# A change to a kernel

A Trainium2 kernel in raw Bass. Each change is traced through the code before it is run; then its result is given, and at the end why.

## The inputs

From the reference program:

~~~python
D_MODEL = 1024
BATCH = 1
SEQ = 256
DEPTH = 2
N_A_LAYERS = DEPTH // 2
N_B_LAYERS = DEPTH - N_A_LAYERS
POOL_WINDOWS = (2, 4, 8, 16)
N_POOL_GROUPS = len(POOL_WINDOWS)
POOL_GROUP = D_MODEL // N_POOL_GROUPS
N_HEADS = 16
QK_NOPE_DIM = 128
QK_ROPE_DIM = 64
QK_DIM = QK_NOPE_DIM + QK_ROPE_DIM
V_DIM = 128
Q_LORA_RANK = 256
KV_LORA_RANK = 128
ROPE_THETA = 10000.0
Q_BLOCK = 128
D_FF = 2816
RMS_EPS = 1e-6
N_EVEN = (DEPTH + 1) // 2
N_ODD = DEPTH // 2
N_NORMS = 6
D_FF_2 = ((8 * D_MODEL // 3 + 127) // 128) * 128
FFN_RES = 0.5
SB_HEADS = 8
SB_HEAD_DIM = 64
SB_WIDTH = SB_HEADS * SB_HEAD_DIM
SB_BLOCK = 128
CONV_CH = D_MODEL // 2
CONV_WIDTH = 31
EVEN_IN = 3 * SB_WIDTH + 2 * CONV_CH
EVEN_OUT = SB_WIDTH + CONV_CH
GLA_HEADS = 4
GLA_KEY = D_MODEL // 2
GLA_VAL = D_MODEL
GLA_DK = GLA_KEY // GLA_HEADS
GLA_DV = GLA_VAL // GLA_HEADS
GATE_RANK = 16
GATE_TAU = 16.0
GLA_CHUNK = 64
ODD_IN = 2 * GLA_KEY + 2 * GLA_VAL + GATE_RANK
NORM_EPS = 1e-6
def setup_inputs(seed=0):
    out = dict(first_inputs(seed))
    for name, value in second_inputs(seed + 1).items():
        if name != "x":
            out[name + "_2"] = value
    return out
def setup_inputs(seed=0):
    import zlib
    import numpy as np
    out = dict(_drawn_inputs(seed))
    spreads = {}
    factors = {'ffn_pre_norm': 2.786,
     'ffn_post_norm': 3.488,
     'kv_in_norm': 7.073,
     'ckv_norm': 7.119,
     'q_lora_norm': 8.0,
     'conv_ln_b_2': 3.471,
     'gla_b_gate_2': 8.0}
    for name, (base, spread) in spreads.items():
        noise = np.random.default_rng([zlib.crc32(name.encode()), seed]).standard_normal(out[name].shape)
        drawn = base * np.exp(spread * noise) if base else spread * noise
        out[name] = __import__('jax').numpy.asarray(drawn.astype(out[name].dtype))
    for name, factor in factors.items():
        out[name] = (out[name] * factor).astype(out[name].dtype)
    return out
~~~

## The kernel

This version passes the check below. Parts that the changes do not touch are left out, as marked.

~~~python
import concourse.bass as bass
from concourse import mybir
from contextlib import ExitStack
P = 128
TOKENS, D, F = 256, 1024, 2816
TT = TOKENS // P
KD = D // P
# ... lines 8 to 13 stand in the diff
LEVELS = 7
EPS = 1e-6
QK_SCALE = float(NOPE + ROPE) ** -0.5
STAGES = (("ffn", 0), ("pool", 0), ("ffn", 1), ("kv", 0), ("ffn", 2), ("mla", 0), ("ffn", 3), ("final", 0),
          ("ffn", 4), ("hyb", 0), ("ffn", 5), ("ffn", 6), ("gla", 0), ("ffn", 7))
A_TILES = {"ffn": NF, "pool": 1, "kv": 2, "mla": 13, "final": 0, "hyb": 14, "gla": 16}
B_TILES = {"ffn": NF, "mla": 4, "gla": 1}
PRE_GAINS = ("ffn0", "pool", "ffn1", "kv", "ffn2", "mla", "ffn3", "ffn4", "hyb", "ffn5", "ffn6", "gla", "ffn7")
COL = {name: KD * i for i, name in enumerate(PRE_GAINS)}
_at = KD * len(PRE_GAINS)
for _name, _n in (("ones", KD), ("ckv", 1), ("q_lora", 2), ("ln_g", 4), ("ln_b", 4), ("conv_b", 4),
                  ("conv_w", 4 * CONV_W), ("bias_row", 1)):
    COL[_name] = _at
    _at += _n
NCOL = _at
ROW_USERS = ("pool", "final", "ffn4", "hyb", "ffn5", "ffn6", "gla", "ffn7")
def stage_plan(stages):
    plan, at = [], dict(a=0, b=0, update=0, norm=0, square=0, xt=0, ffn=0, row=0, y=0, scaled=0, deferred=0)
    for kind, i in stages:
        name = kind + str(i) if kind == "ffn" else kind
        second = kind in ("hyb", "gla") or (kind == "ffn" and i >= 4)
        reuse = bool(plan) and plan[-1]["kind"] == "kv"
        late = kind == "ffn" and not reuse
        s = dict(at, kind=kind, i=i, name=name, second=second, reuse=reuse, late=late)
        pre = 0 if reuse else 2
        mid = {"kv": 2, "mla": 2, "hyb": 2, "gla": 8}.get(kind, 0)
        s["norm_mid"] = at["norm"] + pre
        s["norm_post"] = s["norm_mid"] + mid
        s["square_mid"] = at["square"] + pre * (1 if late else 2)
        s["square_post"] = s["square_mid"] + mid
        plan.append(s)
        at["a"] += A_TILES[kind]
        at["b"] += B_TILES.get(kind, 0)
        at["norm"] += pre + mid + (2 if second else 0)
        at["square"] = s["square_post"] + (4 if second else 0)
        at["xt"] += kind != "final"
        at["ffn"] += kind == "ffn"
        at["row"] += name in ROW_USERS
        at["update"] += kind != "kv"
# ... lines 53 to 56 left out
def build(nc, wa, wb, x, cols_in, rows_in, ident_in, trig_in, pool_in, penal_in, sb_in, gla_in, gate_in,
# ... lines 58 to 64 left out
    with ctx:
        def sb(name, shape, dt=f32):
            return ctx.enter_context(nc.sbuf_tensor(name, shape, dt))
        def sem(name):
            return ctx.enter_context(nc.semaphore(name))
# ... lines 70 to 73 left out
        hiB = [sb(f"hiB{i}", [P, 1024], f32r) for i in range(2)]
        loB = [sb(f"loB{i}", [P, 1024], f32r) for i in range(2)]
# ... lines 76 to 89 left out
        minus_half = sb("minus_half", [P, 1])
        flag = sb("flag", [P, 2])
        act_warm = sb("act_warm", [P, 1])
        ckvh = sb("ckvh", [P, TOKENS], f32r)
        ckvl = sb("ckvl", [P, TOKENS], f32r)
# ... lines 95 to 100 left out
        X = ctx.enter_context(nc.psum_tensor("X", [P, 4, 512], f32))
        Y = ctx.enter_context(nc.psum_tensor("Y", [P, 4, 512], f32))
        def y_tile(t):
            return Y[:, 2 * t:2 * t + 2, :].rearrange("p a b -> p (a b)")
# ... lines 105 to 135 left out
        m_v = rg.take(2, 2, 512)
        m_rot = rg.take(2, 2, TOKENS)
        m_p = rg.take(2, 384)
# ... lines 139 to 185 left out
        a_hi, a_lo, a_free = sem("a_hi"), sem("a_lo"), sem("a_free")
        b_hi, b_lo, b_free = sem("b_hi"), sem("b_lo"), sem("b_free")
# ... lines 188 to 191 left out
        ms_done, eps_done, rstd_done = sem("ms_done"), sem("eps_done"), sem("rstd_done")
# ... lines 193 to 200 left out
        k_rope_done = sem("k_rope_done")
        cq_psum, cqs_done, cq_t, cq_hi, cq_lo = (sem(n) for n in ("cq_psum", "cqs_done", "cq_t", "cq_hi", "cq_lo"))
        mproj_psum, mproj_free = sem("mproj_psum"), [sem("mproj_free0"), sem("mproj_free1")]
# ... lines 204 to 228 left out
        def wait_y(engine, s, t, half=1):
            engine.wait_ge(y_part, 4 * s["y"] + 2 * t + half + 1)
        def wait_h(engine, s, t, half=1):
# ... lines 232 to 237 left out
        def _(sp):
# ... lines 239 to 242 left out
            def load_B(n, p, first=False):
                if not first:
                    sp.wait_ge(b_lo, n - 1)
# ... lines 246 to 282 left out
        def _(pool):
            nc.gpsimd.memset(minus_half[:, :], -0.5).then_inc(half_set, 1)
            nc.gpsimd.memset(flag[:, 0:1], 0.0).then_inc(a_free, 2)
            nc.gpsimd.memset(flag[:, 1:2], 0.0).then_inc(b_free, 2)
# ... lines 287 to 301 left out
            for s in plan:
                def powers(lo, hi):
                    if hi > lo:
                        for n in range(lo, hi):
                            pool.wait_ge(eps_done, n + 1)
                            nc.gpsimd.tensor_tensor(rstd[:, n:n + 1], ms_eps[:, n:n + 1], minus_half[:, :],
                                                    ALU.pow).then_inc(rstd_done, 1)
                before_mixer = {"ffn1": ("mla",), "final": ("hyb",), "ffn5": ("gla",)}.get(s["name"], ())
                powers(s["norm"], s["norm_mid"])
# ... lines 311 to 326 left out
                powers(s["norm_mid"], s["norm_post"])
                if s["second"]:
                    powers(s["norm_post"], s["norm_post"] + 2)
                if s["name"] in ROW_USERS:
                    r = ROW_USERS.index(s["name"])
                    if r + 2 < len(ROW_USERS):
                        pending.append(r + 2)
        @block.scalar
        def _(act):
            def split_A(n, p):
# ... lines 337 to 339 left out
                act.wait_ge(a_free, n + 1)
                nc.scalar.activation(hiA[p][:, :], rawA[p][:, :], ACT.Copy).then_inc(a_hi, 1)
            def split_B(n, p):
                act.wait_ge(b_loaded[p], loads(n, p))
                act.wait_ge(b_free, n + 1)
                nc.scalar.activation(hiB[p][:, :], rawB[p][:, :], ACT.Copy).then_inc(b_hi, 1)
            def mean_square(n, src, junk, scale, part=0):
                nc.scalar.activation(junk, src, ACT.Square, scale=scale,
                                     accum_out=ms[:, n, part:part + 1]).then_inc(ms_done, 1)
            def norm_in(s):
                if not s["reuse"]:
                    for t in range(TT):
                        for half in range(2):
                            wait_h(act, s, t, half)
                            mean_square(s["norm"] + t, h[:, t, HALF[half]], Y[:, 2 * t + half, :], D ** -0.5, half)
            def xt_hi(s, gain):
                for k in range(KD):
                    act.wait_ge(xt_psum, 4 * s["xt"] + k // 2 + 1)
                    nc.scalar.activation(xh[:, k, :], x_pair(k), ACT.Copy,
                                         scale=cols[:, COL[gain] + k:COL[gain] + k + 1]).then_inc(xh_done, 1)
            def norm_out(s):
                for t in range(TT):
                    for half in range(2):
# ... lines 363 to 366 left out
                        mean_square(s["norm_post"] + t, Y[:, 2 * t + half, :], junk, D ** -0.5, half)
            def ffn(s):
# ... lines 369 to 371 left out
                if s["late"]:
                    for t in range(TT):
                        mean_square(s["norm"] + t, h[:, t, :], xs[:, t, :], D ** -0.5)
                nc.scalar.activation(act_warm[:, :], minus_half[:, :], ACT.Silu)
                def step(f, p, first=False, last=False):
                    split_B(b + f, (b + p) % 2)
                    if first and s["late"]:
                        act.wait_ge(root_psum, s["deferred"] + 1)
                        nc.scalar.activation(root, Y[:, 0, 0:TOKENS], ACT.Copy).then_inc(root_done, 1)
                    if s["late"]:
                        act.wait_ge(gate_scaled, NF * s["deferred"] + 1 + f)
                        nc.scalar.activation(act_s[:, p, :], act_s[:, p, :], ACT.Silu).then_inc(silu_done, 1)
                    else:
                        act.wait_ge(gate_psum, e + 1 + f)
                        nc.scalar.activation(act_s[:, p, :], X[:, 2 * p, 0:TOKENS], ACT.Silu).then_inc(silu_done, 1)
                    act.wait_ge(prod_done, e + 1 + f)
                    nc.scalar.activation(act_hh[:, p, :], act_h[:, p, :], ACT.Copy).then_inc(prod_hi, 1)
                    if not last:
                        split_A(a + 2 + f, (a + p) % 2)
                step(0, 0, first=True)
                step(1, 1)
                with act.Fori(1, NF // 2 - 1) as j:
                    step(2 * j, 0)
                    step(2 * j + 1, 1)
                step(NF - 2, 0)
                step(NF - 1, 1, last=True)
                if s["second"]:
                    norm_out(s)
            def pooling(s):
                norm_in(s)
                xt_hi(s, "pool")
                split_A(s["a"] + 1, (s["a"] + 1) % 2)
            def latent(s):
                norm_in(s)
                xt_hi(s, "kv")
                split_A(s["a"] + 1, (s["a"] + 1) % 2)
                for t in range(TT):
                    act.wait_ge(kv_psum, t + 1)
                    mean_square(s["norm_mid"] + t, Y[:, t, 0:P], X[:, t, 0:P], P ** -0.5)
                act.wait_ge(ckv_t, 1)
                nc.scalar.activation(ckvh[:, :], X[:, 2, 0:TOKENS], ACT.Copy,
                                     scale=cols[:, COL["ckv"]:COL["ckv"] + 1]).then_inc(ckv_hi, 1)
                split_A(s["a"] + 2, (s["a"] + 2) % 2)
            def mla(s):
                a, b = s["a"], s["b"]
                norm_in(s)
                xt_hi(s, "mla")
                split_A(a + 1, (a + 1) % 2)
                split_B(b, b % 2)
                for t in range(TT):
                    act.wait_ge(cq_psum, t + 1)
                    mean_square(s["norm_mid"] + t, Y[:, t, 0:2 * P], X[:, t, 0:2 * P], (2 * P) ** -0.5)
                for k in range(2):
                    act.wait_ge(cq_t, k + 1)
# ... lines 426 to 439 stand in the diff
                def exps(i):
                    act.wait_ge(mmax_done, i + 1)
                    if i >= 2:
                        act.wait_ge(mp_t, i - 1)
                    for t in range(TT):
                        c0, c1 = (0, P) if t == 0 else (P, 384)
                        nc.scalar.activation(m_p[:, i % 2, c0:c1], X[:, 2 + i % 2, c0:c1], ACT.Exp,
                                             bias=m_nmax[:, i, t:t + 1], scale=QK_SCALE,
                                             accum_out=m_sum[:, i, t:t + 1]).then_inc(mexp_done, 1)
                def copy_pt(i):
                    act.wait_ge(mp_t, i + 1)
                    if i >= 2:
                        act.wait_ge(mo_psum, i - 1)
                    nc.scalar.activation(m_pt[:, i % 2, :], Y[:, i % 2, 0:384], ACT.Copy).then_inc(mpt_done, 1)
# ... lines 454 to 459 stand in the diff
                        out_hi(i - 2)
                    if 1 <= i <= HEADS:
# ... lines 462 to 470 stand in the diff
                norm_in(s)
                xt_hi(s, "hyb")
                for c in range(CONV_TILES):
                    split_A(a + 1 + c, (a + 1 + c) % 2)
                    act.wait_ge(sg_psum, c + 1)
                    if c >= 2:
                        act.wait_ge(sgated, c - 1)
                    nc.scalar.activation(s_sig[:, c % 2, :], X[:, c, TOKENS:512], ACT.Sigmoid).then_inc(ssig_done, 1)
                for p in range(SB_PAIRS):
                    split_A(a + 5 + p, (a + 5 + p) % 2)
                    act.wait_ge(sqk_psum, p + 1)
                    nc.scalar.activation(s_qk[:, p, 0:TOKENS], X[:, p, 0:TOKENS], ACT.Copy, scale=0.125)
                    nc.scalar.activation(s_qk[:, p, TOKENS:512], X[:, p, TOKENS:512], ACT.Copy).then_inc(sqk_done, 1)
                split_A(a + 9, (a + 9) % 2)
                split_A(a + 10, (a + 10) % 2)
                for t in range(TT):
                    act.wait_ge(sv_psum, t + 1)
                    nc.scalar.activation(s_v[:, t, :], Y[:, t, :], ACT.Copy).then_inc(sv_done, 1)
                def log_parts(i):
                    act.wait_ge(sz_psum, i + 1)
                    z = X[:, i % 2, 0:384]
                    if i >= 2:
                        act.wait_ge(ssp_done, i - 1)
                    nc.scalar.activation(s_abs[:, i % 2, :], z, ACT.Abs).then_inc(s_chain, 1)
                    act.wait_ge(s_chain, 2 * i + 1)
                    nc.scalar.activation(s_exp[:, i % 2, :], s_abs[:, i % 2, :], ACT.Exp, scale=-1.0
                                         ).then_inc(s_chain, 1)
                    act.wait_ge(s_chain, 2 * i + 2)
                    nc.scalar.activation(s_ln[:, i % 2, :], s_exp[:, i % 2, :], ACT.Ln, bias=1.0
                                         ).then_inc(sln_done, 1)
                def weights(i):
                    act.wait_ge(sr_psum, i + 1)
                    if i >= 2:
                        act.wait_ge(so_psum, i - 1)
                    nc.scalar.activation(s_w[:, i % 2, :], X[:, 2 + i % 2, 0:384], ACT.Exp).then_inc(sw_done, 1)
                def pair_hi(p):
                    act.wait_ge(so_psum, 2 * p + 2)
                    nc.scalar.activation(xh[:, p, :], Y[:, 2 + p % 2, 0:TOKENS], ACT.Copy).then_inc(cat_hi, 1)
# ... lines 509 to 523 left out
                for c in range(CONV_TILES):
                    act.wait_ge(scs_done, c + 1)
                    nc.scalar.activation(xh[:, 4 + c, :], s_cs[:, c, :], ACT.Copy).then_inc(cat_hi, 1)
# ... lines 527 to 529 left out
            def gla(s):
# ... lines 531 to 534 left out
                for i in range(GLA_HEADS):
                    split_A(a + 1 + i, (a + 1 + i) % 2)
                    act.wait_ge(gqk_psum, i + 1)
                    nc.scalar.activation(g_qk[:, i, 0:TOKENS], X[:, i, 0:TOKENS], ACT.Copy, scale=float(P) ** -0.5)
                    nc.scalar.activation(g_qk[:, i, TOKENS:512], X[:, i, TOKENS:512], ACT.Copy).then_inc(gqk_done, 1)
# ... lines 540 to 543 left out
                for t in range(TT):
# ... lines 545 to 548 left out
                    nc.scalar.activation(g_exp[:, sl], g_abs[:, sl], ACT.Exp, scale=-1.0).then_inc(g_chain, 1)
# ... lines 550 to 552 left out
                for u in range(8):
# ... lines 554 to 558 left out
                    nc.scalar.activation(g_e.rearrange("p a b -> p (a b)"), x_tile(0), ACT.Exp).then_inc(gexp_done, 1)
                    if u < 6:
                        split_A(a + 7 + u, (a + 7 + u) % 2)
                    if u == 1:
                        for t in range(TT):
                            act.wait_ge(gv_psum, t + 1)
                            nc.scalar.activation(g_v[:, t, :], y_tile(t), ACT.Copy).then_inc(gv_done, 1)
                    if u % 2 == 1:
                        act.wait_ge(gcross_psum, u // 2 + 1)
                        nc.scalar.activation(g_cross[:, u // 2, :], X[:, 0, 0:P], ACT.Copy).then_inc(gcross_done, 1)
# ... lines 569 to 571 left out
                for t in range(TT):
                    for i in range(GLA_HEADS):
                        act.wait_ge(go_psum, 4 * t + i // 2 * 2 + 2)
                        mean_square(s["norm_mid"] + 4 * t + i, y_tile(t)[:, GLA_DV * i:GLA_DV * (i + 1)],
                                    (g_sm if t == 0 else g_e)[:, 2 * i:2 * i + 2, :]
                                    .rearrange("p a b -> p (a b)"), GLA_DV ** -0.5)
                for k in range(KD):
                    act.wait_ge(gcat_psum, k // 2 + 1)
                    nc.scalar.activation(xh[:, k, :], x_pair(k), ACT.Copy).then_inc(cat_hi, 1)
# ... lines 581 to 592 left out
        def _(dve):
# ... lines 594 to 605 left out
            def split_B(n, p):
                dve.wait_ge(b_hi, n + 1)
                nc.vector.tensor_tensor(loB[p][:, :], rawB[p][:, :], hiB[p][:, :].bitcast(f32),
                                        ALU.subtract).then_inc(b_lo, 1)
# ... lines 610 to 633 left out
            def update(s, factor):
                gain = wait_row(s) if s["second"] else None
                for t in range(TT):
                    n = s["norm_post"] + t
                    for half in range(2):
                        cut = HALF[half]
                        y = Y[:, 2 * t + half, :]
# ... lines 641 to 693 left out
            def pooling(s):
# ... lines 695 to 698 left out
                for t in range(TT):
                    for half in range(2):
                        cut = HALF[half]
                        wait_y(dve, s, t, half)
                        link(nc.vector.tensor_tensor(xs[:, t, cut], Y[:, 2 * t + half, :], gain[:, cut], ALU.mult))
# ... lines 704 to 716 left out
                nc.vector.tensor_tensor(tmp[:, 0, :], straight, trig[:, 0, :], ALU.mult).then_inc(vec_chain, 1)
                nc.vector.tensor_tensor(tmp[:, 1, :], swapped, trig[:, 1, :], ALU.mult).then_inc(vec_chain, 1)
                dve.wait_ge(vec_chain, chain[0])
                nc.vector.tensor_tensor(out_ap, tmp[:, 0, :], tmp[:, 1, :], ALU.add).then_inc(done, 1)
            def latent(s):
                norm_in(s)
                xt_lo(s, "kv")
                split_A(s["a"] + 1, (s["a"] + 1) % 2)
                for t in range(TT):
                    n = s["norm_mid"] + t
                    add_eps(n, s["square_mid"] + t + 1, halves=False)
                    dve.wait_ge(rstd_done, n + 1)
                    nc.vector.tensor_scalar(kv_s[:, t, :], Y[:, t, 0:P], rstd[:, n:n + 1], None, ALU.mult
                                            ).then_inc(kvs_done, 1)
                dve.wait_ge(phase_loaded["mla"], 32)
                dve.wait_ge(kv_psum, 3)
                rotate(k_rope[:, :], Y[:, 2, 0:TOKENS], Y[:, 3, 0:TOKENS], kv_rot, k_rope_done)
                dve.wait_ge(ckv_hi, 1)
                nc.vector.scalar_tensor_tensor(ckvl[:, :], X[:, 2, 0:TOKENS], cols[:, COL["ckv"]:COL["ckv"] + 1],
                                               ckvh[:, :].bitcast(f32), ALU.mult, ALU.subtract).then_inc(ckv_lo, 1)
                split_A(s["a"] + 2, (s["a"] + 2) % 2)
            def mla(s):
                a, b = s["a"], s["b"]
                norm_in(s)
                xt_lo(s, "mla")
                split_A(a + 1, (a + 1) % 2)
                split_B(b, b % 2)
                for t in range(TT):
                    n = s["norm_mid"] + t
                    add_eps(n, s["square_mid"] + t + 1, halves=False)
                    dve.wait_ge(rstd_done, n + 1)
                    nc.vector.tensor_scalar(cq_s[:, t, :], Y[:, t, 0:2 * P], rstd[:, n:n + 1], None, ALU.mult
                                            ).then_inc(cqs_done, 1)
                for k in range(2):
                    dve.wait_ge(cq_hi, k + 1)
                    nc.vector.scalar_tensor_tensor(cql[:, k, :], X[:, 2 + k, 0:TOKENS],
                                                   cols[:, COL["q_lora"] + k:COL["q_lora"] + k + 1],
                                                   cqh[:, k, :].bitcast(f32), ALU.mult, ALU.subtract
# ... lines 755 to 762 stand in the diff
                def maxima(i):
                    dve.wait_ge(mscore_psum, i + 1)
                    chain[0] += 2
                    nc.vector.reduce_max(m_max[:, i, 0:1], X[:, 2 + i % 2, 0:P], AX.X).then_inc(vec_chain, 1)
                    nc.vector.reduce_max(m_max[:, i, 1:2], X[:, 2 + i % 2, P:384], AX.X).then_inc(vec_chain, 1)
                    dve.wait_ge(vec_chain, chain[0])
                    nc.vector.tensor_scalar(m_nmax[:, i, :], m_max[:, i, :], -QK_SCALE, None, ALU.mult
                                            ).then_inc(mmax_done, 1)
                def normalise(i):
                    dve.wait_ge(mexp_done, 2 * i + 2)
                    link(nc.vector.reciprocal(m_rsum[:, i, :], m_sum[:, i, :]))
                    for t in range(TT):
                        c0, c1 = (0, P) if t == 0 else (P, 384)
                        nc.vector.tensor_scalar(m_p[:, i % 2, c0:c1], m_p[:, i % 2, c0:c1], m_rsum[:, i, t:t + 1],
                                                None, ALU.mult).then_inc(mp_done, 1)
                def out_lo(i):
# ... lines 779 to 784 stand in the diff
                        maxima(i)
                    if i >= 2:
# ... lines 787 to 795 stand in the diff
                a = s["a"]
                norm_in(s)
                link(nc.vector.memset(s_pad[:, :, 0:CONV_W - 1], 0.0))
                xt_lo(s, "hyb")
                for c in range(CONV_TILES):
                    split_A(a + 1 + c, (a + 1 + c) % 2)
                    dve.wait_ge(ssig_done, c + 1)
                    nc.vector.tensor_tensor(s_pad[:, c, CONV_W - 1:], X[:, c, 0:TOKENS], s_sig[:, c % 2, :],
                                            ALU.mult).then_inc(sgated, 1)
                dve.wait_ge(sgated, CONV_TILES)
                taps = [(j, c) for j in range(CONV_W) for c in range(CONV_TILES)]
                done = [0]
                def conv(n):
                    for j, c in taps[done[0]:done[0] + n]:
                        w = cols[:, COL["conv_w"] + CONV_W * c + j:COL["conv_w"] + CONV_W * c + j + 1]
                        src = s_pad[:, c, j:j + TOKENS]
                        if j == 0:
                            ins = nc.vector.tensor_scalar(s_acc[:, c, :], src, w,
                                                          cols[:, COL["conv_b"] + c:COL["conv_b"] + c + 1],
                                                          ALU.mult, ALU.add)
                        else:
                            dve.wait_ge(conv_done, done[0] + 1 - CONV_TILES)
                            ins = nc.vector.scalar_tensor_tensor(s_acc[:, c, :], src, w, s_acc[:, c, :],
                                                                 ALU.mult, ALU.add)
                        ins.then_inc(conv_done, 1)
                        done[0] += 1
                for p in range(6):
                    split_A(a + 5 + p, (a + 5 + p) % 2)
                    conv(9)
                def softplus(i):
                    dve.wait_ge(sln_done, i + 1)
                    z = X[:, i % 2, 0:384]
                    if i >= 2:
                        dve.wait_ge(sr_psum, i - 1)
                    link(nc.vector.scalar_tensor_tensor(s_sp[:, i % 2, :], z, 0.0, s_ln[:, i % 2, :],
                                                        ALU.max, ALU.add))
                    nc.vector.tensor_tensor(s_spm[:, i % 2, :], s_sp[:, i % 2, :], s_mask, ALU.mult
                                            ).then_inc(ssp_done, 1)
                def pair_lo(p):
                    dve.wait_ge(cat_hi, p + 1)
                    nc.vector.tensor_tensor(xl[:, p, :], Y[:, 2 + p % 2, 0:TOKENS], xh[:, p, :].bitcast(f32),
# ... lines 837 to 848 left out
                for t in range(TT):
                    n = s["norm_mid"] + t
# ... lines 851 to 853 left out
                for t in range(TT):
                    n = s["norm_mid"] + t
# ... lines 856 to 869 left out
            def gla(s):
# ... lines 871 to 909 left out
                for t in range(TT):
                    for i in range(GLA_HEADS):
                        n = s["norm_mid"] + 4 * t + i
# ... lines 913 to 931 left out
        def _(pe):
            owed = []
            def say(ins):
                if owed:
                    ins.then_inc(owed.pop(0), 1)
# ... lines 937 to 943 left out
            def by_tokens(out_ap, ah, al, wh, wl, first, last):
                mm(out_ap, ah, wh, start=first, stop=False)
                mm(out_ap, ah, wl, start=False, stop=False)
                return mm(out_ap, al, wh, start=False, stop=last)
            def transposes(s, t):
                if s["reuse"] and t == 0:
                    pe.wait_ge(ckv_lo, 1)
                    pe.wait_ge(k_rope_done, 1)
# ... lines 952 to 962 left out
            def wait_x(s, k=KD - 1):
                pe.wait_ge(xl_done, KD * s["xt"] + k + 1)
# ... lines 965 to 972 left out
            def first_block(s, out_ap, other_ap, done, other_done):
# ... lines 974 to 983 left out
                owed.append(a_free)
            def row_tile(n, k0, rows, width, act_of, dst, first, last, marks=False):
                wh = bank_view(hiA[n % 2], rows, width)
                wl = bank_view(loA[n % 2], rows, width)
                for t in range(TT):
                    for half in range(width // 512):
                        for r in range(rows):
                            ah, al = act_of(k0 + r)
                            sl = slice(512 * half, 512 * half + 512)
                            ins = by_tokens(dst(t, half), ah[:, P * t:P * t + P], al[:, P * t:P * t + P],
# ... lines 994 to 996 left out
                if marks:
                    owed.append(a_free)
                else:
                    ins.then_inc(a_free, 1)
            def x_of(k):
                return xh[:, k, :], xl[:, k, :]
            def y_half(t, half):
                return Y[:, 2 * t + half, :]
            def ffn(s):
# ... lines 1006 to 1014 left out
                def gate_up(f, p, fresh=False):
# ... lines 1016 to 1019 left out
                    if fresh and s["late"]:
                        for t in range(TT):
                            n = s["norm"] + t
                            pe.wait_ge(rstd_done, n + 1)
                            ins = mm(Y[:, 0, P * t:P * t + P], rstd[:, n:n + 1].broadcast_to([P, P]), ident[:, :],
# ... lines 1025 to 1027 left out
                    owed.append(a_free)
                def down_half(p, t, half, first=False, last=False):
                    pb = (b + p) % 2
                    sl = slice(512 * half, 512 * half + 512)
                    return by_tokens(y_half(t, half), act_hh[:, p, P * t:P * t + P],
                                     act_hl[:, p, P * t:P * t + P], hiB[pb][:, sl], loB[pb][:, sl], first, last)
                def down(f, p, first=False):
                    pe.wait_ge(b_lo, b + 1 + f)
# ... lines 1036 to 1039 left out
                    ins.then_inc(b_free, 1)
# ... lines 1041 to 1052 left out
                pe.wait_ge(b_lo, b + NF - 1)
                pe.wait_ge(prod_lo, e + NF - 1)
                for half in range(2):
                    down_half(0, 0, half)
                down_half(0, 1, 0)
                pe.wait_ge(b_lo, b + NF)
                pe.wait_ge(prod_lo, e + NF)
                for half in range(2):
                    down_half(1, 0, half, last=True).then_inc(y_part, 1)
                down_half(0, 1, 1).then_inc(b_free, 1)
                for half in range(2):
                    down_half(1, 1, half, last=True).then_inc(y_part, 1)
                owed.append(b_free)
            def pooling(s):
                pe.wait_ge(phase_loaded["pool"], 16)
                for k in range(KD):
                    pe.wait_ge(xs_done, 4 * s["scaled"] + 3 + k // 4)
                    m = pool_m[:, k // 2, :]
                    mm(x_pair(k), xs[:, 0, P * k:P * k + P], m[:, 0:TOKENS], start=True, stop=False)
                    ins = mm(x_pair(k)[:, P:TOKENS], xs[:, 1, P * k:P * k + P], m[:, TOKENS:384],
                             start=False, stop=True)
                    if k % 2:
                        ins.then_inc(xt_psum, 1)
                n = s["a"]
                wait_A(n)
                wait_x(s)
                wh = bank_view(hiA[n % 2], 4, 2, 256)
                wl = bank_view(loA[n % 2], 4, 2, 256)
                for t in range(TT):
                    for g in range(4):
                        for r in range(2):
                            ah, al = x_of(2 * g + r)
                            ins = by_tokens(y_tile(t)[:, 256 * g:256 * g + 256], ah[:, P * t:P * t + P],
                                            al[:, P * t:P * t + P], wh[:, g, r, :], wl[:, g, r, :],
                                            r == 0, r == 1)
                        if g % 2:
                            ins.then_inc(y_part, 1)
                owed.append(a_free)
# ... lines 1091 to 1097 stand in the diff
                    wh = bank_view(hiA[n % 2], 4, 512)
                    wl = bank_view(loA[n % 2], 4, 512)
# ... lines 1100 to 1105 stand in the diff
                        if j == 1:
                            ins.then_inc(kv_psum, 1)
                    for q in range(2):
                        for r in range(4):
                            k = 4 * j + r
                            sl = slice(P + P * q, 2 * P + P * q)
                            ins = by_weights(Y[:, 2 + q, 0:TOKENS], wh[:, r, sl], wl[:, r, sl], k,
                                             k == 0, k == KD - 1)
                    if j == 1:
                        ins.then_inc(kv_psum, 1)
                    owed.append(a_free)
                for t in range(TT):
                    pe.wait_ge(kvs_done, t + 1)
                    ins = nc.tensor.transpose(X[:, 2, P * t:P * t + P], kv_s[:, t, :], ident[:, :])
                    if t == 0:
                        say(ins)
                ins.then_inc(ckv_t, 1)
            def mla(s):
# ... lines 1124 to 1139 stand in the diff
                        ins = nc.tensor.transpose(X[:, 2 + k, P * t:P * t + P], cq_s[:, t, P * k:P * k + P],
                                                  ident[:, :])
                        if t == 0:
# ... lines 1143 to 1187 stand in the diff
                        pe.wait_ge(mproj_free[0], 4 * g + 4)
                        pe.wait_ge(mproj_free[1], 4 * g + 4)
                    if i >= 2:
                        pe.wait_ge(mexp_done, 2 * i - 2)
                    qk, pair, r = m_qk[:, g % 2, j, :], m_qr[:, g % 2, j // 2, :], slice(64 * (j % 2), 64 * (j % 2) + 64)
                    for t in range(TT):
                        keys = P * (t + 1)
                        dst = X[:, 2 + i % 2, P * t:P * t + keys]
                        mm(dst, qk[:, P * t:P * t + P], qk[:, TOKENS:TOKENS + keys], start=True, stop=False)
                        mm(dst, pair[r, P * t:P * t + P], k_rope[r, 0:keys], start=False, stop=False)
                        ins = mm(X[:, 2 + i % 2, 2 * P * t:2 * P * t + P], ident[:, :], causal, start=False, stop=True)
                    ins.then_inc(mscore_psum, 1)
                def transpose_p(i):
                    pe.wait_ge(mp_done, 2 * i + 2)
                    if i >= 2:
                        pe.wait_ge(mpt_done, i - 1)
                    for c in range(3):
                        src = (0, P, 2 * P)[c]
                        ins = nc.tensor.transpose(Y[:, i % 2, P * c:P * c + P], m_p[:, i % 2, src:src + P], ident[:, :])
                    ins.then_inc(mp_t, 1)
                def weigh(i):
                    g, j = i // GROUP, i % GROUP
                    pe.wait_ge(mpt_done, i + 1)
                    if i >= 2:
                        pe.wait_ge(mo_lo, i - 1)
                    v = m_v[:, g % 2, :, P * j:P * j + P]
                    pt = m_pt[:, i % 2, :]
                    dst = Y[:, 2 + i % 2, 0:TOKENS]
                    mm(dst, v[:, 0, :], pt[:, 0:TOKENS], start=True, stop=False)
                    mm(dst[:, P:TOKENS], v[:, 1, :], pt[:, TOKENS:384], start=False, stop=True).then_inc(mo_psum, 1)
                projections(0)
                pe.wait_ge(phase_loaded["mla"], 32)
                for i in range(HEADS + 2):
                    if i < HEADS:
                        scores(i)
                    if i >= 2:
                        weigh(i - 2)
                    if 1 <= i <= HEADS:
# ... lines 1226 to 1233 left out
            def hyb(s):
# ... lines 1235 to 1239 left out
                for c in range(1, CONV_TILES):
# ... lines 1241 to 1243 left out
                    owed.append(a_free)
                for p in range(SB_PAIRS):
# ... lines 1246 to 1249 left out
                    owed.append(a_free)
                for j in range(2):
# ... lines 1252 to 1254 left out
                    for t in range(TT):
                        for r in range(4):
                            ah, al = x_of(4 * j + r)
                            ins = by_tokens(Y[:, t, :], ah[:, P * t:P * t + P], al[:, P * t:P * t + P],
# ... lines 1259 to 1261 left out
                    owed.append(a_free)
                pe.wait_ge(sqk_done, SB_PAIRS)
                def z_products(i, bank, alone):
                    r = slice(64 * (i % 2), 64 * (i % 2) + 64)
                    q, k = s_qk[r, i // 2, 0:TOKENS], s_qk[r, i // 2, TOKENS:512]
                    yield mm(X[:, bank, 0:TOKENS], k[:, 0:P], q, start=True, stop=alone)
                    yield mm(X[:, bank, TOKENS:384], k[:, P:TOKENS], q[:, P:TOKENS], start=True, stop=alone)
# ... lines 1269 to 1272 left out
                def rest(i):
                    bank = 2 + i % 2
                    pe.wait_ge(ssp_done, i + 1)
                    sp = s_spm[:, i % 2, :]
                    z = z_products(i, bank, False)
                    next(z)
                    mm(X[:, bank, 0:TOKENS], s_neg_tri, sp[:, 0:TOKENS], start=False, stop=False)
                    mm(X[:, bank, P:TOKENS], s_neg_ones, sp[:, TOKENS:384], start=False, stop=False)
                    mm(X[:, bank, 0:P], ident[:, :], s_pen, start=False, stop=True)
                    next(z)
                    mm(X[:, bank, TOKENS:384], s_neg_tri, sp[:, TOKENS:384], start=False, stop=False)
                    mm(X[:, bank, TOKENS:384], ident[:, :], s_pen, start=False, stop=True).then_inc(sr_psum, 1)
                def weigh(i):
# ... lines 1286 to 1289 left out
                    dst = Y[r, 2 + p % 2, 0:TOKENS]
# ... lines 1291 to 1321 left out
            def gla(s):
# ... lines 1323 to 1328 left out
                for i in range(1, GLA_HEADS):
# ... lines 1330 to 1332 left out
                    owed.append(a_free)
                pe.wait_ge(b_lo, b + 1)
                pe.wait_ge(gqk_done, 1)
                wh, wl = bank_view(hiB[b % 2], KD, P), bank_view(loB[b % 2], KD, P)
# ... lines 1337 to 1339 left out
                owed.append(b_free)
                def value_tile(n, j, mark):
                    wait_A(n)
                    wh, wl = bank_view(hiA[n % 2], 2, D), bank_view(loA[n % 2], 2, D)
                    for t in range(TT):
                        for half in range(2):
                            for r in range(2):
                                ah, al = x_of(2 * j + r)
                                sl = slice(512 * half, 512 * half + 512)
                                ins = by_tokens(y_half(t, half), ah[:, P * t:P * t + P], al[:, P * t:P * t + P],
# ... lines 1350 to 1352 left out
                    owed.append(a_free)
# ... lines 1354 to 1413 left out
def shape_constants():
# ... lines 1415 to 1430 left out
    before = (i[:, None] < i[None, :]).astype(np.float32)
# ... lines 1432 to 1435 left out
    for v in range(LEVELS):
# ... lines 1437 to 1441 left out
        level.append(m / 16.0)
        mask.append((mid[:, None] == mid[None, :]) & ~upper[:, None] & upper[None, :])
    level += [(i[:, None] > i[None, :]) / 16.0, (i[:, None] <= i[None, :]) / 16.0]
    mask.append(np.eye(P) > 0)
    gla = np.concatenate(level + mask, 1)
    return ident, trig, pool, causal, sbc, gla.astype(np.float32)
def lay_out(w):
# ... lines 1449 to 1458 left out
    for l in range(2):
        for n in ("ffn1", "ffn2"):
            m = w[n + "_w_in_2"][l]
            ffns.append((m[:, :F], m[:, F:], w[n + "_w_out_2"][l]))
    for kind, i in STAGES:
        if kind == "ffn":
            g, u, d = ffns[i]
            wa.append(np.stack([column_tiles(g), column_tiles(u)], 2))
            wb.append(d.reshape(NF, P, D))
        if kind == "pool":
            wa.append(w["pool_w"][0].reshape(4, 2, P, 256).transpose(2, 0, 1, 3)[None])
        if kind == "kv":
# ... lines 1471 to 1473 left out
            wa.append(m.reshape(2, 4, P, 512).transpose(0, 2, 1, 3))
        if kind == "mla":
            wa.append(blocks(w["w_dq"][0], KD)[None])
            q = w["w_uq"][0].reshape(2, P, HEADS, NOPE + ROPE)
            for g in range(4):
# ... lines 1479 to 1483 left out
                wa.append(np.concatenate([nope] + rot, 1)[None])
                uk = w["w_uk"][:, GROUP * g:GROUP * (g + 1)].reshape(P, 512)
                uv = w["w_uv"][:, GROUP * g:GROUP * (g + 1)].reshape(P, 512)
                wb.append(np.concatenate([uk, uv], 1)[None])
            wa.append(w["w_o"][0].reshape(8, 2, P, D).transpose(0, 2, 1, 3))
        if kind == "hyb":
            m = w["hyb_w_in_2"][0]
            q, k, v, u, g = (m[:, 512 * n:512 * n + 512] for n in range(5))
            wa.append(np.stack([column_tiles(u), column_tiles(g)], 2))
            wa.append(np.stack([column_tiles(q), column_tiles(k)], 2))
            wa.append(v.reshape(2, 4, P, 512).transpose(0, 2, 1, 3))
            wa.append(w["hyb_w_out_2"][0].reshape(4, 2, P, D).transpose(0, 2, 1, 3))
        if kind == "gla":
            m = w["gla_w_in_2"][0]
            wa.append(np.stack([column_tiles(m[:, 0:512]), column_tiles(m[:, 512:1024])], 2))
            for n in (1024, 2048):
                wa.append(m[:, n:n + 1024].reshape(4, 2, P, D).transpose(0, 2, 1, 3))
            wa.append(w["gla_w_out_2"][0].reshape(4, 2, P, D).transpose(0, 2, 1, 3))
            lr = np.concatenate([m[:, 3072:], np.zeros((D, P - 16), m.dtype)], 1)
            wb.append(blocks(lr, KD)[None])
# ... lines 1504 to 1536 left out
~~~

## The check

Each version is built for the chip and then run in the instruction-level simulator with its race detector on. The run must end, and the outputs must be finite and agree with the reference within bounds. A version can fail by a data race, a semaphore race, a deadlock, NaN or inf, wrong values, a read of memory that it has not written, or a refusal by the build. The simulator fills memory that was never written with NaN and refuses most reads of bytes that still belong to an earlier tile.

## Change 1, to the kernel above

~~~diff
--- before.py
+++ after.py
@@ -8,6 +8,7 @@
 NF = F // P
 HEADS, ROPE, NOPE = 16, 64, 128
 GROUP = 4
+AHEAD = {3: 1, 7: 2, 11: 3, 14: 4}
 SB_PAIRS = 4
 CONV_W, CONV_TILES = 31, 4
 GLA_HEADS, GLA_DV = 4, 256
@@ -426,14 +427,15 @@
                     nc.scalar.activation(cqh[:, k, :], X[:, 2 + k, 0:TOKENS], ACT.Copy,
                                          scale=cols[:, COL["q_lora"] + k:COL["q_lora"] + k + 1]).then_inc(cq_hi, 1)
                 def projections(g):
+                    for t in range(TT):
+                        act.wait_ge(mproj_psum, 8 * g + 1 + t)
+                        nc.scalar.activation(m_v[:, g % 2, t, :], X[:, t, :], ACT.Copy
+                                             ).then_inc(mproj_free[t], 1)
                     for i in range(GROUP):
-                        act.wait_ge(mproj_psum, 8 * g + i + 1)
+                        act.wait_ge(mproj_psum, 8 * g + i + 3)
                         nc.scalar.activation(m_qk[:, g % 2, i, :], X[:, i % 2, :], ACT.Copy
                                              ).then_inc(mproj_free[i % 2], 1)
-                    for t in range(TT):
-                        act.wait_ge(mproj_psum, 8 * g + 7 + t)
-                        nc.scalar.activation(m_v[:, g % 2, t, :], X[:, t, :], ACT.Copy
-                                             ).then_inc(mproj_free[t], 1)
+                def ahead(g):
                     split_A(a + 2 + g, (a + 2 + g) % 2)
                     if g < 3:
                         split_B(b + g + 1, (b + g + 1) % 2)
@@ -454,6 +456,8 @@
                 def out_hi(i):
                     act.wait_ge(mo_psum, i + 1)
                     nc.scalar.activation(oh(i), Y[:, 2 + i % 2, 0:TOKENS], ACT.Copy).then_inc(mo_hi, 1)
+                ahead(0)
+                nc.scalar.activation(act_warm[:, :], minus_half[:, :], ACT.Exp)
                 projections(0)
                 for i in range(HEADS + 2):
                     if i >= 2:
@@ -462,9 +466,11 @@
                         copy_pt(i - 1)
                     if i < HEADS:
                         exps(i)
+                    if i in AHEAD:
+                        ahead(AHEAD[i])
                     if i < 12 and i % 4 == 1:
                         projections(i // 4 + 1)
-                for n in range(a + 6, a + 14):
+                for n in range(a + 7, a + 14):
                     split_A(n, n % 2)
             def hyb(s):
                 a = s["a"]
@@ -755,8 +761,9 @@
                                                    ).then_inc(cq_lo, 1)
                 def projections(g):
                     for p in range(2):
-                        dve.wait_ge(mproj_psum, 8 * g + 5 + p)
+                        dve.wait_ge(mproj_psum, 8 * g + 7 + p)
                         rotate(m_qr[:, g % 2, p, :], X[:, p, 0:TOKENS], X[:, p, TOKENS:512], m_rot[:, p], mproj_free[p])
+                def ahead(g):
                     split_A(a + 2 + g, (a + 2 + g) % 2)
                     if g < 3:
                         split_B(b + g + 1, (b + g + 1) % 2)
@@ -779,6 +786,7 @@
                     dve.wait_ge(mo_hi, i + 1)
                     nc.vector.tensor_tensor(ol(i), Y[:, 2 + i % 2, 0:TOKENS], oh(i).bitcast(f32),
                                             ALU.subtract).then_inc(mo_lo, 1)
+                ahead(0)
                 projections(0)
                 for i in range(HEADS + 2):
                     if i < HEADS:
@@ -787,9 +795,11 @@
                         out_lo(i - 2)
                     if i < HEADS:
                         normalise(i)
+                    if i in AHEAD:
+                        ahead(AHEAD[i])
                     if i < 12 and i % 4 == 1:
                         projections(i // 4 + 1)
-                for n in range(a + 6, a + 14):
+                for n in range(a + 7, a + 14):
                     split_A(n, n % 2)
                 update(s, 1.0)
             def hyb(s):
@@ -1091,7 +1101,6 @@
             def latent(s):
                 transposes(s, 0)
                 transposes(s, 1)
-                wait_x(s)
                 for j in range(2):
                     n = s["a"] + j
                     wait_A(n)
@@ -1100,6 +1109,8 @@
                     for t in range(TT):
                         for r in range(4):
                             k = 4 * j + r
+                            if t == 0:
+                                wait_x(s, k)
                             ah, al = x_of(k)
                             ins = by_tokens(Y[:, t, 0:P], ah[:, P * t:P * t + P], al[:, P * t:P * t + P],
                                             wh[:, r, 0:P], wl[:, r, 0:P], k == 0, k == KD - 1)
@@ -1124,16 +1135,30 @@
                 a, b = s["a"], s["b"]
                 transposes(s, 0)
                 transposes(s, 1)
-                wait_x(s)
+                def bank(g, c):
+                    if 4 * g + c // 2:
+                        pe.wait_ge(mproj_free[c % 2], 4 * g + c // 2)
+                def values(g):
+                    m = b + g
+                    pe.wait_ge(b_lo, m + 1)
+                    for t in range(TT):
+                        bank(g, t)
+                        ins = by_tokens(X[:, t, :], ckvh[:, P * t:P * t + P], ckvl[:, P * t:P * t + P],
+                                        hiB[m % 2][:, 512:1024], loB[m % 2][:, 512:1024], True, True)
+                        ins.then_inc(mproj_psum, 1)
                 wait_A(a)
                 wh, wl = bank_view(hiA[a % 2], KD, 256), bank_view(loA[a % 2], KD, 256)
                 for t in range(TT):
                     for k in range(KD):
+                        if t == 0:
+                            wait_x(s, k)
                         ah, al = x_of(k)
                         ins = by_tokens(Y[:, t, 0:256], ah[:, P * t:P * t + P], al[:, P * t:P * t + P],
                                         wh[:, k, :], wl[:, k, :], k == 0, k == KD - 1)
                     ins.then_inc(cq_psum, 1)
                 owed.append(a_free)
+                pe.wait_ge(k_rope_done, 1)
+                values(0)
                 pe.wait_ge(cqs_done, 2)
                 for k in range(2):
                     for t in range(TT):
@@ -1143,45 +1168,35 @@
                             say(ins)
                     ins.then_inc(cq_t, 1)
                 pe.wait_ge(cq_lo, 2)
-                pe.wait_ge(k_rope_done, 1)
                 def by_latent(out_ap, wh, wl, xh_, xl_, first, last):
                     mm(out_ap, wh, xh_, start=first, stop=False)
                     mm(out_ap, wh, xl_, start=False, stop=False)
                     return mm(out_ap, wl, xh_, start=False, stop=last)
                 def projections(g):
                     n, m = a + 1 + g, b + g
+                    if g:
+                        values(g)
                     wait_A(n)
-                    pe.wait_ge(b_lo, m + 1)
                     nh = hiA[n % 2][:, 0:1024].rearrange("p (h k c) -> p h k c", h=4, k=2)
                     nl = loA[n % 2][:, 0:1024].rearrange("p (h k c) -> p h k c", h=4, k=2)
                     rh = hiA[n % 2][:, 1024:2048].rearrange("p (s h k c) -> p s h k c", s=2, h=2, k=2)
                     rl = loA[n % 2][:, 1024:2048].rearrange("p (s h k c) -> p s h k c", s=2, h=2, k=2)
                     uh, ul = hiB[m % 2], loB[m % 2]
-                    fill = 4 * g
-                    def bank(c):
-                        if fill + c // 2:
-                            pe.wait_ge(mproj_free[c % 2], fill + c // 2)
                     for i in range(GROUP):
-                        bank(i)
+                        bank(g, 2 + i)
                         for k in range(2):
                             by_latent(X[:, i % 2, 0:TOKENS], nh[:, i, k, :], nl[:, i, k, :], cqh[:, k, :],
                                       cql[:, k, :], k == 0, k == 1)
                         by_latent(X[:, i % 2, TOKENS:512], uh[:, P * i:P * i + P], ul[:, P * i:P * i + P],
                                   ckvh[:, :], ckvl[:, :], True, True).then_inc(mproj_psum, 1)
                     for p in range(2):
-                        bank(4 + p)
+                        bank(g, 6 + p)
                         for q in range(2):
                             for k in range(2):
                                 ins = by_latent(X[:, p, TOKENS * q:TOKENS * q + TOKENS], rh[:, q, p, k, :],
                                                 rl[:, q, p, k, :], cqh[:, k, :], cql[:, k, :], k == 0, k == 1)
                         ins.then_inc(mproj_psum, 1)
-                    owed.append(a_free)
-                    for t in range(TT):
-                        bank(6 + t)
-                        ins = by_tokens(X[:, t, :], ckvh[:, P * t:P * t + P], ckvl[:, P * t:P * t + P],
-                                        uh[:, 512:1024], ul[:, 512:1024], True, True)
-                        ins.then_inc(mproj_psum, 1)
-                    owed.append(b_free)
+                    owed.extend((a_free, b_free))
                 def scores(i):
                     g, j = i // GROUP, i % GROUP
                     if j == 0:
~~~

### Trace

1. The hunks in order.
 - `AHEAD` is a new constant dict.
 - ACT `projections(g)`: the `m_v` copies move first (`mproj_psum` 8g+1, 8g+2). The `m_qk` copies wait 8g+3..8g+6. The splits move into `ahead(g)`.
 - ACT calls `ahead(0)` and an Exp into `act_warm` before `projections(0)`. It calls `ahead(AHEAD[i])` at i = 3, 7, 11, 14, and the tail starts at a+7.
 - DVE: the rotate waits become 8g+7+p, with the same `ahead` and tail changes.
 - PE `latent`: `wait_x(s)` becomes a wait per k at t == 0.
 - PE `mla`: `bank(g, c)` and `values(g)` are new. `values(0)`, which writes X banks 0 and 1, runs right after the cq products and before `pe.wait_ge(cqs_done, 2)`. The `k_rope_done` wait moves up.
 - PE `projections(g)`: values come first, the bank indices are 2+i and 6+p, and `owed.extend((a_free, b_free))` closes the group.

2. Do the `mproj_psum` counts match? PE increments it for v0, v1, qk0..qk3, rot0, rot1, eight per group. For g = 0, ACT waits 1, 2, then 3..6, and DVE waits 7, 8. For g = 3 these are 25, 26, then 27..30, and 31, 32. Every consumer waits for its own fill, closed by `act.wait_ge(mproj_psum, 8 * g + i + 3)`.

3. Do the `mproj_free` counts match? Bank 0 is filled by c = 0, 2, 4, 6. The frees come from ACT (v0), ACT (qk0), ACT (qk2), DVE (rotate 0). `bank(g, c)` waits 4g + c//2: at g = 0 none, 1, 2, 3; at g = 1, 4, 5, 6, 7; at g = 3, c = 6, 15. Each free follows a fill that itself waited for the previous free, so no other increment can meet the wait. Bank 1 is the same. `scores` still waits 4g+4 on both.

4. Can the A tiles deadlock? `split_A(n)` waits `a_free` n+1. The count is 2 initially plus one per freed tile, so tiles up to n-2 must be freed. `ahead(0)` splits a+2 and needs tile a freed. That increment is owed after the cq products, and the next PE products are those of `values(0)`. They wait only `k_rope_done` 1 and `b_lo` b+1, and both engines run `split_B(b)` before `ahead(0)`. The code of `mm` that pays the debt is left out. If it did not pay, the `say(ins)` on the cq transposes would, and those need only `cqs_done`, which precedes `ahead(0)` in DVE order. No cycle either way.

5. The later trips. `ahead(1)` at i = 3 splits a+3 and b+2, and needs a+1 and b freed. These are owed at the end of `projections(0)`, and the following score products can pay both. `ahead(2)` at i = 7 splits a+4 and b+3, after group 1. `ahead(3)` at i = 11 splits a+5, `ahead(4)` at i = 14 splits a+6 and needs a+4, used by group 3 (consumers take group 3 at i = 9). Group 2 at i = 5 needs a+3 (split at i = 3), and group 3 at i = 9 needs a+4 (split at i = 7). The tail a+7..a+13 completes 13 tiles after a. No tile is skipped or doubled.

6. Is `m_v` overwritten too soon? Group 2 writes `m_v[:, 0]`, last read by `weigh(3)`. PE's loop reaches `weigh(3)` at i = 5. The placement of the PE call to `projections` is left out, but ACT and DVE take group 2 at i = 5. If PE does too, `weigh(3)` is issued before `values(2)`. The Trainium skill's TensorE page states that matmuls complete in program order, so `mproj_psum` 17 follows that read.

7. Does the per-k wait in `latent` lose anything? At j = 0 it waits k = 0..3, at j = 1 k = 4..7, each at t == 0 before the first read of `x_of(k)`. The t = 1 and `by_weights` reads follow on PE. These products write Y. The junk writes into X banks 0 and 1 wait `kv_psum`, incremented at j == 1, after all of `xl_done`. Closed.

8. Is `xh`/`xl` in `mla` covered? At t == 0 all eight k are waited for, so the readers of the X transposes have finished before `values(0)`. That clears the transposed data from banks 0 and 1.

9. Who else uses X banks 0 and 1 at that time? ACT, unchanged:
 `act.wait_ge(cq_psum, t + 1)`
 `mean_square(s["norm_mid"] + t, Y[:, t, 0:2 * P], X[:, t, 0:2 * P], (2 * P) ** -0.5)`
 The third argument is `junk`, the output of the Square activation. So ACT writes X bank 0, columns 0..255, after `cq_psum` 1, and X bank 1 after `cq_psum` 2. Now PE writes `X[:, t, :]`, columns 0..511 of the same banks, in `values(0)`.

10. Does anything order those two writes? PE before `values(0)` t = 0: `wait_ge(k_rope_done, 1)` was met in the kv stage. `wait_ge(b_lo, b + 1)` comes from DVE's `split_B(b)`, fed by ACT's `split_B(b)`, both of which precede the mean squares in their queues. `bank(0, 0)` has `4 * 0 + 0` = 0 and emits no wait, and `bank(0, 1)` likewise. So PE waits on nothing produced after a mean square. Conversely, ACT's mean squares wait only for `cq_psum`, incremented before the values. Previously `pe.wait_ge(cqs_done, 2)` stood in front of every write to X banks 0 and 1. That count needs `rstd_done`, which needs the mean squares. The change moved `values(0)` ahead of it.

11. How close are they in time? For t = 0, the t = 1 cq products (24 of 256 columns) give ACT time, though no semaphore records it. For t = 1, `cq_psum` 2 releases the bank 1 mean square just as PE starts the values. Three 512-wide products go to bank 0 and then three to bank 1, while ACT runs about 256 elements plus fixed cost into bank 1. The Trainium skill's PSUM page says two engines on one bank and quadrant at once is a collision, and ordering must be by semaphore. If ACT's junk landed late it would also spoil v before the `m_v` copy, but the unordered pair is met first.

12. Other places. The cq transposes write X banks 2 and 3, apart from the values. `cqs_done` still precedes them, and `cq_lo` still precedes the `by_latent` products. The Exp warm-up reads the set `minus_half` and writes the scratch `act_warm` on ACT alone, legal operands. `ckvh`/`ckvl` were finished in the kv stage. No further fault.

13. Weighing: the counts and tile order hold, so a hang is unlikely. The unordered PE and ACT writes to X banks 0 and 1 exist on every schedule and come early in `mla`. The forecast is a data race; wrong values would be only its consequence.

Verdict before the run: it fails with a data race (chance of passing: 4 in 100).

### Result

The version failed with a data race.

~~~text
PsumBankConflict: PSUM bank conflict (core 0): PE WRITE(X) and the earlier Activation WRITE(X) both use PSUM bank 0, partitions 0-31, and nothing orders them: the earlier instruction is Activation instruction #343 and engine PE is only synchronized with Activation instructions through #342.
Prior Instruction I-1078 : ACT Activation wait:S[cq_psum]>=1 out=[dt.float32@X_set:[[2048, 128], [1, 256]], dt.float32@ms_set+24:[[104, 128], [1, 1]]] in=[dt.float32@Y_set:[[2048, 128], [1, 256]], 0, 0.0625, 0] func=ActivationFunctionType.Square  update:S[ms_done]++1
Current Instruction I-6084 :  PE Matmult wait:S[b_lo]>=67 out=[dt.float32@X_set:[[2048, 128], [1, 512]]] in=[dt.float32r@hiB0_set+512:[[1024, 128], [1, 512]], dt.float32r@ckvh_set:[[256, 128], [1, 128]]] start_tensor_calc=True stop_tensor_calc=False tile_size=(128, 128) tile_position=(0, 0)  update:S[a_free]++1
~~~

## Trying a fix

Steps 9 and 10 found it: Activation #343 is the first mean square, writing junk to X bank 0, and I-6084 is the first `values(0)` product. Junk in banks 2 and 3 suffices: `wait_x` clears their readers, and `cqs_done` guards their next write. The early values stay unheld.

~~~diff
--- before.py
+++ after.py
@@ -422,5 +422,5 @@
                 for t in range(TT):
                     act.wait_ge(cq_psum, t + 1)
-                    mean_square(s["norm_mid"] + t, Y[:, t, 0:2 * P], X[:, t, 0:2 * P], (2 * P) ** -0.5)
+                    mean_square(s["norm_mid"] + t, Y[:, t, 0:2 * P], X[:, 2 + t, 0:2 * P], (2 * P) ** -0.5)
                 for k in range(2):
                     act.wait_ge(cq_t, k + 1)
~~~

PE fills only X banks 0 and 1 until `cqs_done` 2, which follows both mean squares through `ms_done`, `eps_done` and `rstd_done`. The junk follows `cq_psum`, hence all of `xl_done`, so banks 2 and 3 have no readers left. No semaphore count or space total changes. The remaining risk is a second fault in the moved splits or group order, hidden so far; the printed counts and tile order hold, so a pass is likely. Chance of passing: 87 in 100.

The patched version passed the check.

The pass confirms that the junk's place in banks 0 and 1 was the fault; the patched version was not run on a chip. It cures the fault: no wait is added, and the early values and the rest of the change stay. "PE fills only X banks 0 and 1" holds from `cq_psum` on: the x transposes before it fill X too. The chain through `ms_done` and `eps_done` guesses at the left-out `add_eps`.

## Why change 1 failed

The rule that decides is in the Trainium skill's PSUM page: two engines on one bank and quadrant must be ordered by semaphore. Before the change, `pe.wait_ge(cqs_done, 2)` stood before every projection write to X and very likely implied that both Squares were done. That page reports error 1004 and mostly dropped ACT writes, so a chip is exposed to harm.

The trace in hindsight. Steps 9 and 10 decided it: the junk write set against `values(0)`, then each PE wait traced to something queued before the Square. The message's `a_free` update on the values product settles step 4's doubt: that product pays the debt. Step 6 rested on the unprinted place of PE's `projections` call, step 8 on the unprinted `x_pair`, and step 10's link from `rstd_done` back to the Squares on the unprinted `add_eps`. Step 10's "every write to X banks 0 and 1" is too wide: the x transposes of `mla`, which step 8 places in those banks, come before that wait. The patched version keeps the rest of the change, so the check found no count or tile-order fault there, as steps 2 to 5 held.

To carry over. When an engine's access to PSUM moves ahead of a semaphore wait, list every other engine's access to the same banks and quadrants that the wait covered, junk outputs of `accum_out` activations included. Each one needs a wait that orders it, or, as in the patch, a place outside those banks or quadrants.
